# A change to a kernel

A Trainium2 kernel in raw Bass. Each change is traced through the code before it is run; then its result is given, and at the end why.

## The inputs

From the reference program:

~~~python
D_MODEL = 1024
BATCH = 1
SEQ = 256
DEPTH = 1
DEC_BATCH = 1
DEC_SEQ = 1024
PAST_LEN = 128
N_ATT_HEADS = 16
N_KV_GROUPS = 4
ATT_HEAD_DIM = D_MODEL // N_ATT_HEADS
ATT_WIDTH = N_ATT_HEADS * ATT_HEAD_DIM
KV_WIDTH = N_KV_GROUPS * ATT_HEAD_DIM
WINDOW = 128
BLOCK = 128
N_MLSTM_HEADS = 4
MLSTM_WIDTH = D_MODEL
MLSTM_HEAD_DIM = MLSTM_WIDTH // N_MLSTM_HEADS
CHUNK = 128
FORGET_BIAS = 3.0
D_FF = 2816
CONV_WIDTH = 3
EPS = 1e-6
SPLIT_SIZES = (ATT_WIDTH, KV_WIDTH, KV_WIDTH,
               MLSTM_WIDTH, MLSTM_WIDTH, MLSTM_WIDTH, MLSTM_WIDTH,
               2 * N_MLSTM_HEADS, 2 * N_MLSTM_HEADS, 2 * D_MODEL)
IN_WIDTH = int(sum(SPLIT_SIZES))
SPLIT_POINTS = tuple(int(c) for c in np.cumsum(SPLIT_SIZES)[:-1])
kernel_name = "hybrid_bidir_mlstm_swa_encoder"
F32 = jnp.float32
_drawn_inputs = setup_inputs
def setup_inputs(seed: int = 0) -> dict:
    key = jax.random.key(seed)
    ks = jax.random.split(key, 20)
    nrm = lambda k, shape, s: jax.random.normal(k, shape, F32) * s
    gain = lambda k, n: 1.0 + nrm(k, (DEPTH, n), 0.05)
    return {
        "x_prompt": nrm(ks[0], (BATCH, SEQ, D_MODEL), 1.0),
        "x_sample": nrm(ks[1], (DEC_BATCH, DEC_SEQ, D_MODEL), 1.0),
        "pre_mix_norm": gain(ks[2], D_MODEL),
        "w_in": nrm(ks[3], (DEPTH, D_MODEL, IN_WIDTH), D_MODEL ** -0.5),
        "b_in": nrm(ks[4], (DEPTH, IN_WIDTH), 0.02),
        "attn_sink": nrm(ks[5], (DEPTH, N_ATT_HEADS), 0.5),
        "mlstm_norm": gain(ks[6], MLSTM_WIDTH),
        "w_att_branch": nrm(ks[7], (DEPTH, ATT_WIDTH, D_MODEL), ATT_WIDTH ** -0.5),
        "w_mlstm_branch": nrm(ks[8], (DEPTH, MLSTM_WIDTH, D_MODEL), MLSTM_WIDTH ** -0.5),
        "w_out": nrm(ks[9], (DEPTH, D_MODEL, D_MODEL), D_MODEL ** -0.5),
        "post_mix_norm": gain(ks[10], D_MODEL),
        "pre_ffn_norm": gain(ks[11], D_MODEL),
        "w_ffn_up": nrm(ks[12], (DEPTH, D_MODEL, 2 * D_FF), D_MODEL ** -0.5),
        "ffn_conv_w": nrm(ks[13], (DEPTH, CONV_WIDTH, D_FF), CONV_WIDTH ** -0.5),
        "ffn_conv_b": nrm(ks[14], (DEPTH, D_FF), 0.02),
        "w_ffn_down": nrm(ks[15], (DEPTH, D_FF, D_MODEL), D_FF ** -0.5),
        "post_ffn_norm": gain(ks[16], D_MODEL),
    }
def setup_inputs(seed=0):
    import zlib
    import numpy as np
    out = dict(_drawn_inputs(seed))
    spreads = {}
    factors = {'attn_sink': 7.523, 'ffn_conv_b': 4.97}
    for name, (base, spread) in spreads.items():
        noise = np.random.default_rng([zlib.crc32(name.encode()), seed]).standard_normal(out[name].shape)
        drawn = base * np.exp(spread * noise) if base else spread * noise
        out[name] = __import__('jax').numpy.asarray(drawn.astype(out[name].dtype))
    for name, factor in factors.items():
        out[name] = (out[name] * factor).astype(out[name].dtype)
    return out
~~~

## The kernel

This version passes the check below. Parts that the changes do not touch are left out, as marked.

~~~python
import numpy as np
import concourse.bass as bass
from concourse import mybir
F32 = mybir.dt.float32
F32R = mybir.dt.float32r
ALU = mybir.AluOpType
ACT = mybir.ActivationFunctionType
AX = mybir.AxisListType
P = 128
D = 1024
KT = D // P
SEQ_A, SEQ_B = 256, 1024
T = SEQ_A + SEQ_B
# ... lines 14 to 20 left out
FT = FF // P
# ... lines 22 to 32 left out
M_UNITS, A_UNITS = 8, 7
# ... lines 34 to 39 left out
FRONT = 6
ITEMS = FT
BOTH = FT - FRONT
RING = 4
U_ITEM, U_DOWN = 2 * FRONT, 2 * FRONT + 2 * ITEMS
HT = FT // 2
PAIRS = KT // 2
BT = (T - SEQ_A) // 2
HALF = BT // 2
SUBS = [*range(FRONT // 2, HT), *range(FRONT // 2)]
SLICES = [(0, 3), (3, 6), (6, 9), (9, HT)]
DRING = 6
STEPS = PAIRS * len(SLICES)
U_END = U_DOWN + 2 * STEPS
S_POS = {"S2": 0, "S4": 1, "S3": 2, "S1": 3}
# ... lines 55 to 57 left out
AREA_1 = [(0, 3, 0), (3, 6, 11), (6, 8, 14), (8, HT, 3)]
AREA_2 = [(0, 3, 17), (3, 6, 22), (6, 8, 28), (8, HT, 25)]
SIDE_PIECES = [("fA", 0, 1, 0), ("fA", 1, 3, 1), ("B11", 0, 1, 11), ("B11", 1, 3, 12), ("B21", 0, 1, 14),
               ("B21", 1, 3, 15), ("fA", 3, 6, 3), ("B11", 3, 6, 17), ("B21", 3, 6, 22), ("fA", 6, 8, 6),
               ("fA", 8, HT, 8), ("B11", 6, 7, 28), ("B11", 7, 8, 25), ("B21", 6, 7, 29), ("B21", 7, 8, 20),
               ("B11", 8, HT, 30), ("B21", 8, 10, 26), ("B21", 10, HT, 21)]
N_FIRST = len(SIDE_PIECES)
for _n, (_, _name) in enumerate(DOWN):
    SIDE_PIECES += [(_name, *_p) for _p in (AREA_2 if _n in (1, 3) else AREA_1)]
# ... lines 67 to 82 stand in the diff
SQUARES = [("A", p) for p in range(PAIRS)] + [("C11", p) for p in range(PAIRS)]
SQUARES += [("C12", p) for p in range(PAIRS)] + [("C22", p) for p in range(PAIRS)]
# ... lines 85 to 92 left out
BLOCK_OF = {"P1": "A11", "P6": "S2", "P5": "S1", "P2": "A12", "P7": "S3", "P3": "S4", "P4": "A22"}
# ... lines 94 to 169 left out
def stored(c, i):
    front = sum(t % 2 == c for t in range(FRONT))
    items = sum(c in item_chunks(n) for n in range(i + 1))
    return 16 * (2 * front + (2 if c == 0 else 1) * items)
# ... lines 174 to 185 left out
def sums_done(n, step):
    return 4 * ITEMS + 2 * (n - FIRST_SUMS) + step
# ... lines 188 to 195 left out
def stored_rounds(r):
    return 16 * r
# ... lines 198 to 227 left out
    last = [("if", 0, 2)]
# ... lines 229 to 240 left out
    last = {}
# ... lines 242 to 246 left out
        last[bank] = (eng, count[eng])
# ... lines 248 to 250 left out
    return max(i for i, (u, _) in enumerate(BRANCH) if u == p % KT) + NBR * (p // KT)
# ... lines 252 to 257 left out
def build(nc, w, wdn, xt, cols, bvo, sink, outs):
# ... lines 259 to 266 left out
    s_d = nc.dram_tensor("weight_sum_scratch", (PAIRS, P, 4 * HT * P), F32).ap()
# ... lines 268 to 271 left out
    def at(name, off, shape, dt=F32):
        return nc.alloc_sbuf_tensor_at(name, shape, dt, offset=base + off)
# ... lines 274 to 322 left out
    r_f = at("r_f", 163904, [P, T])
    r_b = at("r_b", 169024, [P, T])
    r_m = at("r_m", 174144, [P, T])
# ... lines 326 to 329 left out
    r_rst = at("r_rst", 197312, [P, T])
# ... lines 331 to 367 left out
    res_a = [at(f"res_a{h}", SLOT_AT + m * 4096, [P, PAIRS, SEQ_A]) for h, m in enumerate((6, 16))]
    res_b2 = [at(f"res_b2{h}", SLOT_AT + m * 4096, [P, PAIRS, BT]) for h, m in enumerate((20, 30))]
    res_b1 = [[at(f"res_b1_0{h}", 196608 + 4096 * h, [P, PAIRS, HALF]) for h in range(2)],
              [at(f"res_b1_1{h}", SLOT_AT + m * 4096, [P, PAIRS, HALF]) for h, m in enumerate((6, 16))]]
    sq_y = [at("sq_y0", 204800, [P, BT]), at("sq_y1", SLOT_AT + 32 * 4096, [P, BT])]
    acc_y = {"A": at("acc_a", 206976, [P, BT]), "B2": at("acc_b2", 209024, [P, BT]),
             "B1": at("acc_b1", SLOT_AT + 32 * 4096 + 2048, [P, BT])}
    stage = at("stage", 206976, [P, 4, 2 * P])
    s_stage = {n: at(f"s_stage{n}", 35840, [P, 4, n * P]) for n in (2, 3)}
    D_AT = [(12288, 32768), (0, 20480), (3072, 23552), (6144, 26624), (9216, 29696), (15360, 41984)]
    du_h = [at(f"down_h{n}", h, [P, 6, P], F32R) for n, (h, _) in enumerate(D_AT)]
    du_l = [at(f"down_l{n}", lo, [P, 6, P], F32R) for n, (_, lo) in enumerate(D_AT)]
    du_raw = [at(f"down_raw{n}", lo, [P, 6, P]) for n, (_, lo) in enumerate(D_AT)]
    B_AT = [(3072, 23552), (14336, 39424), (29184, 8704)]
    blk_h = [at(f"block_h{n}", h, [P, HT, P], F32R) for n, (h, _) in enumerate(B_AT)]
    blk_l = [at(f"block_l{n}", lo, [P, HT, P], F32R) for n, (_, lo) in enumerate(B_AT)]
    blk_raw = [at(f"block_raw{n}", lo, [P, HT, P]) for n, (_, lo) in enumerate(B_AT)]
    ones = at("ones", 211552, [P, P])
    ps = nc.alloc_psum_tensor("ps", [P, 8, 512], F32)
    def sem(name):
        return nc.alloc_semaphore(name)
    s_unit = [sem(f"unit_landed{k}") for k in range(SLOTS)]
    s_split = sem("unit_split")
# ... lines 391 to 403 left out
    s_wh = sem("unit_hi_by_scalar")
# ... lines 405 to 407 left out
    s_bvo = sem("bias_vo_landed")
# ... lines 409 to 419 stand in the diff
    p_w = sem("inter_rows_stored")
# ... lines 421 to 494 left out
    s_f = [sem("f_stored0"), sem("f_stored1")]
    fr_b12 = sem("front_last_use_of_b12")
    w_sum = sem("w_sums")
# ... lines 498 to 503 left out
    d_lo = sem("side_piece_lo")
# ... lines 505 to 511 stand in the diff
    s_out = sem("out_stored")
# ... lines 513 to 523 left out
    def side_tile(name, u, part):
        _, a, b, m = SIDE_PIECES[PIECE_OF[(name, u)][0]]
        return slots[(m, b - a)][:, u - a, part]
    def load_token_round(eng, m, r):
        for k in range(2):
            src = f_d[2 * SUBS[m] + k, :, SEQ_A:T].rearrange("p (h r t) -> p h r t", h=2, r=2)
            eng.dma_start(stage[:, 2 * k:2 * k + 2], src[:, :, r]).then_inc(s_tl, 16)
    def store_token_round(eng, m, r):
        eng.dma_start(t_d[m, r].rearrange("p (k t) -> p k t", k=4), stage[:]).then_inc(s_tst, 16)
# ... lines 533 to 591 left out
        return sum(updates(d, n) for n in range(i + 1))
# ... lines 593 to 601 left out
    with ctx_block as block:
        @block.sync
        def _(sp):
# ... lines 605 to 644 left out
            m_first = [lambda k=k: load(lambda hh: m_unit(0, k), 0) for k in range(M_UNITS)]
# ... lines 646 to 652 left out
            load_x(2)
            sp.dma_start(bias_vo[:], bvo[0:1, :].to_broadcast([P, 2 * DH])).then_inc(s_bvo, 16)
# ... lines 655 to 667 stand in the diff
            for q, rows in ((0, r_li), (1, r_f), (2, r_m), (3, r_b)):
                for d in range(2):
# ... lines 670 to 804 left out
            def load_down(d):
# ... lines 806 to 810 left out
                sp.dma_start(du_raw[d % DRING][:, 0:2 * (b - a)].rearrange("p k c -> p (k c)"),
                             wdn[p, 1 - top, :, 2 * a * P:2 * b * P]).then_inc(s_unit[d % SLOTS], 16)
# ... lines 813 to 817 left out
            def store_first(t, buf, n):
                sp.wait_ge(c_f, n + 1)
                sp.dma_start(f_d[t, :, 0:256], cv[buf][:, 0:256]).then_inc(s_f[buf], 16)
                sp.dma_start(f_d[t, :, 256:F0], cv[buf][:, 257:F0 + 1]).then_inc(s_f[buf], 16)
            def store_f(i):
                for c in item_chunks(i):
                    if c == 0:
                        store_first(item_tile(i), 0, conv_of(i, 0))
                    else:
                        sp.wait_ge(c_f, conv_of(i, 1) + 1)
                        sp.dma_start(f_d[item_tile(i), :, F0:T], cv[1][:, 0:F1]).then_inc(s_f[1], 16)
            def load_piece(n):
# ... lines 830 to 839 left out
                if name in T_POS:
                    at_pos = slice(HALF * T_POS[name], HALF * T_POS[name] + HALF)
                    for r in range(2):
                        sp.dma_start(slots_raw[(m, b - a)][:, :, 1, HALF * r:HALF * r + HALF],
# ... lines 844 to 846 left out
                t0 = SEQ_A + BT * (name == "B22")
# ... lines 848 to 876 stand in the diff
                name = DOWN[q][0]
                if bl > 2:
                    sp.wait_ge(s_used, ffn_used(U_END + bl - 3))
                src, parts, pos = (wdn[p, 1], 2, 1) if name == "A22" else (s_d[p], 4, S_POS[name])
                for a, b, n in ((0, 9, 3), (9, HT, 2)):
                    sp.dma_start(blk_raw[bl % 3][:, a:b].rearrange("p (s k) c -> p s (k c)", k=n),
# ... lines 883 to 912 left out
            for i in range(ITEMS):
                if i:
                    store_f(i - 1)
                if i == BOTH:
                    sp.wait_ge(s_f[0], stored(0, BOTH - 1))
                    sp.wait_ge(s_f[1], stored(1, -1))
# ... lines 919 to 947 left out
            store_f(ITEMS - 1)
            sp.wait_ge(s_f[1], stored(1, ITEMS - 1))
# ... lines 950 to 952 left out
            for n in range(4, STEPS):
                load_down(2 * n)
                load_down(2 * n + 1)
            sp.wait_ge(s_tst, stored_rounds(len(ROUNDS) + len(ROUNDS_LATE)))
            sp.wait_ge(s_used, ffn_used(U_DOWN + 2 * STEPS - 7))
# ... lines 958 to 964 stand in the diff
            sp.wait_ge(s_used, ffn_used(U_DOWN + 2 * STEPS - 2))
# ... lines 966 to 968 left out
            sp.wait_ge(s_used, ffn_used(U_DOWN + 2 * STEPS - 1))
# ... lines 970 to 999 left out
        def _(pool):
# ... lines 1001 to 1012 left out
            def take(unit_of, h):
# ... lines 1014 to 1022 left out
                last.then_inc(s_split, 1)
# ... lines 1024 to 1029 left out
            def take_rest(n):
# ... lines 1031 to 1035 left out
                last.then_inc(s_split, 1)
            def take_low(n):
                pool.wait_ge(s_wh, n)
# ... lines 1039 to 1042 left out
                last.then_inc(s_split, 1)
# ... lines 1044 to 1049 left out
            nc.gpsimd.tensor_tensor(unit_h[:, 0, :, low], unit_raw[:, 0, :, low], unit_h[:, 0, :, low].bitcast(F32),
                                    ALU.subtract).then_inc(s_split, 1)
# ... lines 1052 to 1123 left out
            def unit_lo(j, kts=KT):
                slot = ffn_slot(j)
                pool.wait_ge(s_wh, M_UNITS + (j if j < U_ITEM else j - 2 * ITEMS) + 1)
# ... lines 1127 to 1131 left out
                last.then_inc(s_split, 1)
# ... lines 1133 to 1148 left out
            def item_lo(i):
                for n, name in enumerate(BLOCKS if i else BLOCKS_FIRST):
                    if i >= BOTH and n == 0:
                        continue
                    if n < 2:
                        pool.wait_ge(w_sum, 4 * i + 3)
                    if name == "S2":
                        pool.wait_ge(w_sum, 4 * i + 4)
# ... lines 1157 to 1181 left out
            for i in range(ITEMS):
                item_lo(i)
            for d in range(2 * STEPS):
                a, b = slice_of(d // 2)
                pool.wait_ge(s_wh, M_UNITS + U_DOWN + d - 2 * ITEMS + 1)
                if d // 2 >= FIRST_SUMS:
                    pool.wait_ge(w_sum, sums_done(d // 2, 1 + d % 2))
                for k in range(0, 2 * (b - a), 2):
                    last = nc.gpsimd.tensor_tensor(du_l[d % DRING][:, k:k + 2], du_raw[d % DRING][:, k:k + 2],
                                                   du_h[d % DRING][:, k:k + 2].bitcast(F32), ALU.subtract)
# ... lines 1192 to 1203 stand in the diff
            for c in range(2):
                for n, k in enumerate(POOL_ADDS):
# ... lines 1206 to 1208 left out
        def unit_hi_ffn(act, j):
            if j < U_ITEM or U_DOWN <= j < U_END:
# ... lines 1211 to 1213 left out
                nc.scalar.activation(unit_h[:, slot, 0:k], unit_raw[:, slot, 0:k], ACT.Identity).then_inc(s_wh, 1)
        def halves_act(act):
# ... lines 1216 to 1260 left out
            def sums_hi(c, name):
                act.wait_ge(t_add, 2 * SIDE_SUMS.index((c, name)) + 2)
# ... lines 1263 to 1266 left out
            def second_hi(name):
                act.wait_ge(n_h2, KT + (4 if name == "B11" else KT))
                act.wait_ge(s_x1, 16 * KT)
                for q in (0, 2):
                    nc.scalar.activation(cmb[1][:, PART[name][0], q:q + 2], cmb_raw[1][:, RAW[name], q:q + 2],
                                         ACT.Identity).then_inc(t_hi, 1)
# ... lines 1273 to 1277 left out
            def gelu(n, buf, width):
                act.wait_ge(c_cv, n + 1)
                nc.scalar.activation(cv[buf][:, 0:width], cv[buf][:, 0:width], ACT.Gelu_apprx_tanh).then_inc(c_ge, 1)
            def front_a(t):
# ... lines 1282 to 1284 left out
                if t > 1:
                    act.wait_ge(c_cv, t - 1)
                    act.wait_ge(s_f[t % 2], 32 * (t // 2))
# ... lines 1288 to 1370 left out
            def item_hi(i, names):
                for name in names:
# ... lines 1373 to 1375 left out
                    else:
                        act.wait_ge(w_sum, 4 * i + {"S1": 1, "S3": 3, "S2": 2, "A12": 2, "S4": 4}[name])
                    hi, lo, raw = block_of(i, name)
                    nc.scalar.activation(hi, raw, ACT.Identity).then_inc(w_hi, 1)
# ... lines 1380 to 1382 left out
            def down_hi(d):
                a, b = slice_of(d // 2)
                act.wait_ge(s_unit[d % SLOTS], down_landed(d))
                nc.scalar.activation(du_h[d % DRING][:, 0:2 * (b - a)], du_raw[d % DRING][:, 0:2 * (b - a)], ACT.Identity
                                     ).then_inc(s_wh, 1)
            def piece_hi(n):
                _, a, b, m = SIDE_PIECES[n]
                k, landed = piece_landed(n)
                act.wait_ge(s_fl[k], landed)
                nc.scalar.activation(slots[(m, b - a)][:, :, 0], slots_raw[(m, b - a)][:, :, 1], ACT.Identity).then_inc(t_hi, 1)
# ... lines 1393 to 1398 left out
            for i in range(ITEMS):
# ... lines 1400 to 1433 left out
                for c in cs:
                    act.wait_ge(g_dve, item_dve(i, 2, c))
                    act.wait_ge(s_f[c], stored(c, i - 1))
                    middle_tap(conv_of(i, c), item_tile(i), c, (1, 3)[c], (W0, F1)[c])
                if i + 1 < ITEMS:
                    item_hi(i + 1, BLOCKS[6:])
                if i == ITEMS - 1:
                    down_hi(2)
                if BOTH <= i < ITEMS - 1:
# ... lines 1443 to 1448 stand in the diff
                stat = stat_of(g)
# ... lines 1450 to 1464 left out
                nc.scalar.activation(dst, src, ACT.Square).then_inc(q_sq[2], 1)
# ... lines 1466 to 1475 stand in the diff
                if p == 0:
                    act.wait_ge(c_f, conv_of(ITEMS - 1, 1) + 1)
                    act.wait_ge(s_f[1], stored(1, ITEMS - 1))
                nc.scalar.activation(k0[:, p], ps[:, bank + 4], ACT.Copy)
                nc.scalar.activation(ya[:, PAIRS + p], ps[:, bank + 2, 0:SEQ_A], ACT.Copy)
                nc.scalar.activation(ya[:, p], ps[:, bank, 0:SEQ_A], ACT.Copy).then_inc(g_act, 1)
# ... lines 1482 to 1506 stand in the diff
                    block_hi(0)
# ... lines 1508 to 1510 left out
                elif n == STEPS - 1:
                    block_hi(1)
                    piece_hi(N_FIRST + 6)
# ... lines 1514 to 1519 stand in the diff
            sides_at = {0: (7,), 5: (8, 9), 6: (10, 11), 9: (12, 13), 10: (14, 15), 13: (16, 17), 14: (18, 19)}
# ... lines 1521 to 1544 left out
        def _(act):
# ... lines 1546 to 1561 left out
            def x_hi(c):
                a, b = CHUNKS[c]
                for k in range(KT):
                    act.wait_ge(s_xn, c * KT + k + 1)
                    nc.scalar.activation(ht_h[:, k, a:b], xs[:, k, a:b], ACT.Identity).then_inc(s_xh, 1)
            def unit_hi(n):
                act.wait_ge(s_unit[n % SLOTS], 16 * (n // SLOTS + 1))
                nc.scalar.activation(unit_h[:, n % SLOTS], unit_raw[:, n % SLOTS], ACT.Identity).then_inc(s_wh, 1)
# ... lines 1570 to 1619 left out
            evac_m(2, 0)
            unit_hi(5)
# ... lines 1622 to 1628 stand in the diff
            evac_m(8, 0)
            unit_hi(8)
# ... lines 1631 to 1776 left out
            def evac_pt(j, h):
                act.wait_ge(a_t, lin(lambda k: NB * k + j + 1, h))
                for n in range(len(kblocks(j))):
                    nc.scalar.activation(prob_h[:, n], ps[:, TURN_BANK[n], :], ACT.Identity).then_inc(a_pt, 1)
            def split_keys(h):
                act.drain()
                act.wait_ge(a_avt, lin(lambda k: k + 1, h))
                nc.scalar.activation(kk_h[:, 0:SEQ_A], kk_t[:, 0:SEQ_A], ACT.Identity).then_inc(a_kh, 1)
            def split_other_keys():
                nc.scalar.activation(kk_h[:, SEQ_A:T], kk_t[:, SEQ_A:T], ACT.Identity).then_inc(a_kh, 1)
# ... lines 1787 to 1811 left out
            def ym_hi(c):
# ... lines 1813 to 1815 left out
                for k in range(KT):
                    nc.scalar.activation(yh[:, k, a:b], y_c[min(c, 1)][:, k], ACT.Identity).then_inc(b_hi, 1)
            def ya_hi(c):
# ... lines 1819 to 1821 left out
                for k in range(KT):
                    nc.scalar.activation(yh[:, k, a:b], y_c[c][:, k], ACT.Identity).then_inc(b_hi, 1)
# ... lines 1824 to 1890 left out
        def _(dve):
# ... lines 1892 to 1928 left out
            for c, (a, b) in enumerate(CHUNKS):
# ... lines 1930 to 1940 left out
                for k in range(KT + 1):
                    if k < KT:
                        V.scalar_tensor_tensor(xs[:, k, a:b], xs[:, k, a:b], colt[:, C_PRE + k:C_PRE + k + 1],
                                               ps[:, 2 + c, 0:b - a], ALU.mult, ALU.mult).then_inc(s_xn, 1)
# ... lines 1945 to 1951 left out
            V.memset(r_f[0:36], 0.0)
# ... lines 1953 to 1959 stand in the diff
            V.memset(r_rst[32:36].rearrange("p (c t) -> p c t", t=P)[:, :, P - 1:P], 0.0)
# ... lines 1961 to 1967 stand in the diff
            V.tensor_tensor_scan(r_b[0:4], r_rst[0:4], r_f[0:4], 0.0, ALU.mult, ALU.add)
            V.tensor_tensor_scan(r_b[32:36][:, ::-1], r_rst[32:36][:, ::-1], r_f[32:36][:, ::-1], 0.0,
                                 ALU.mult, ALU.add)
            for n, (a, b) in enumerate(((0, SEQ_A), (SEQ_A, T))):
                V.tensor_tensor_scan(r_m[0:4, a:b], r_f[0:4, a:b], r_li[0:4, a:b], 0.0, ALU.add, ALU.max)
                evac_vo(n, 0)
                V.tensor_tensor_scan(r_m[32:36, a:b][:, ::-1], r_f[32:36, a:b][:, ::-1],
                                     r_li[32:36, a:b][:, ::-1], 0.0, ALU.add, ALU.max)
            dve.drain()
            mch = r_m[:, :].rearrange("p (c t) -> p c t", t=P)
# ... lines 1978 to 1991 left out
            V.tensor_tensor(r_f[0:36].rearrange("p (c t) -> p c t", t=P), uch[0:36],
                            r_mp[0:36].unsqueeze(2).to_broadcast([36, NB, P]), ALU.add)
# ... lines 1994 to 2000 stand in the diff
                    V.tensor_copy(tokcol[:], ps[:, 2, 0:320].rearrange("p (q r) -> p q r", q=4)).then_inc(p_tc, 1)
                evac_vo(blk, 0)
            def weights(i, h):
# ... lines 2004 to 2007 left out
                V.tensor_tensor(ex[i % 2][:], ex[i % 2][:], kept, ALU.mult).then_inc(m_a, 1)
# ... lines 2009 to 2243 left out
            def h2_value(c, k):
# ... lines 2245 to 2248 left out
                V.scalar_tensor_tensor(out, x1[c][:, k].rearrange("p (s t) -> p s t", s=2),
                                       colt[:, C_PREFFN + k:C_PREFFN + k + 1],
                                       rs[c].rearrange("p (s t) -> p s t", s=2), ALU.mult, ALU.mult).then_inc(n_h2, 1)
# ... lines 2252 to 2292 left out
            def outer_taps(n, t, buf, at_a, width):
# ... lines 2294 to 2298 left out
                V.scalar_tensor_tensor(out, a_s[buf][:, at_a + 1:at_a + 1 + width],
                                       colt[:, C_CW + 2 * FT + t:C_CW + 2 * FT + t + 1], out,
                                       ALU.mult, ALU.add).then_inc(c_cv, 1)
            def gated_first(n, buf, g0, g1):
# ... lines 2303 to 2306 left out
                V.tensor_tensor(f[:, 321:640], f[:, 321:640], g1[:, 0:319], ALU.mult).then_inc(c_f, 1)
# ... lines 2308 to 2313 left out
            def block_sums(i):
# ... lines 2315 to 2322 left out
                V.tensor_tensor(x_raw[0][:], a21, a22, ALU.add).then_inc(w_sum, 1)
                dve.drain()
                V.tensor_tensor(x_raw[1][:], x_raw[0][:], a11, ALU.subtract).then_inc(w_sum, 1)
                V.tensor_tensor(a21, a11, a21, ALU.subtract).then_inc(w_sum, 1)
            def last_block_sum(i):
# ... lines 2328 to 2330 left out
                V.tensor_tensor(x_raw[2][:], block_of(i, "A12")[2], x_raw[1][:], ALU.subtract).then_inc(w_sum, 1)
# ... lines 2332 to 2415 left out
            def piece_lo(n):
                _, a, b, m = SIDE_PIECES[n]
# ... lines 2418 to 2425 stand in the diff
                    V.tensor_tensor(x22, x21, x22, ALU.add)
                    V.tensor_tensor(x21, x11, x21, ALU.subtract)
                    dve.drain()
                    V.tensor_tensor(x11, x22, x11, ALU.subtract)
                    dve.drain()
                    V.tensor_tensor(x12, x12, x11, ALU.subtract).then_inc(v_ts, 1)
                else:
                    V.tensor_tensor(x11, x12, x11, ALU.subtract)
                    V.tensor_tensor(x12, x22, x12, ALU.subtract)
                    dve.drain()
                    V.tensor_tensor(x22, x22, x11, ALU.subtract)
                    dve.drain()
                    V.tensor_tensor(x21, x21, x22, ALU.subtract).then_inc(v_ts, 1)
            def weight_sums(n):
                a, b = slice_of(n)
                ns = b - a
                bottom, top = du_raw[2 * n % DRING], du_raw[(2 * n + 1) % DRING]
# ... lines 2443 to 2454 stand in the diff
            def first_block_lo(i):
# ... lines 2456 to 2458 left out
            for i in range(ITEMS):
# ... lines 2460 to 2465 left out
                if i == ITEMS - 1:
# ... lines 2467 to 2471 left out
                if i + 1 < ITEMS:
                    block_sums(i + 1)
# ... lines 2474 to 2480 stand in the diff
                    second_sums_lo("T4")
# ... lines 2482 to 2495 left out
                if i + 1 < ITEMS:
                    last_block_sum(i + 1)
                for n in PIECES_LONE.get(i - BOTH, ()) if i < ITEMS - 1 else PIECES_LAST[1]:
                    piece_lo(n)
# ... lines 2500 to 2506 stand in the diff
                dve.drain()
                for c in cs:
# ... lines 2509 to 2511 left out
                    else:
                        dve.wait_ge(c_ge, n + 1)
                        f = cv[1]
                        V.tensor_tensor(f[:, 0:319], f[:, 0:319], kept_of(i, 0, 1)[:, 3:322], ALU.mult)
                        V.tensor_tensor(f[:, 319:641], f[:, 319:641], kept_of(i, 2, 1), ALU.mult).then_inc(c_f, 1)
            def add_square_y(q):
                dve.wait_ge(q_sq[2], SQUARES.index(q) + 1)
# ... lines 2519 to 2531 left out
            def c11_pair(p):
                dve.wait_ge(s_used, ffn_used(U_DOWN + 2 * len(SLICES) * (p + 1) - 1))
# ... lines 2534 to 2539 left out
            for n in range(STEPS):
                if n == 0:
                    for k in range(9, 15):
# ... lines 2543 to 2554 stand in the diff
                q, p = divmod(bl, PAIRS)
                if bl == 0:
# ... lines 2557 to 2579 left out
                dve.wait_ge(s_used, ffn_used(U_END + bl))
# ... lines 2581 to 2594 left out
            def last_part(n):
# ... lines 2596 to 2598 left out
                V.tensor_tensor(out, ps[:, LAST_BANK[(p, c)], 0:HALF], out, ALU.add).then_inc(g_dve, 1)
# ... lines 2600 to 2614 left out
        def _(pe):
# ... lines 2616 to 2635 left out
            def unit_group(kind, u, c, h, shift=0, before=None):
# ... lines 2637 to 2641 left out
                if c == 0:
                    pe.wait_ge(s_split, lin(lambda k: unit(k + shift, u) + 1, h))
# ... lines 2644 to 2646 left out
            def vo_group(blk, h, shift=0):
# ... lines 2648 to 2651 left out
                if blk == 0 and h + shift == 0:
                    pe.wait_ge(s_wh, M_UNITS)
# ... lines 2654 to 2656 left out
                    pe.wait_ge(s_split, m_unit(0, 7) + 1)
# ... lines 2658 to 2661 left out
                if blk == 0:
                    pe.wait_ge(s_split, lin(lambda k: m_unit(k + shift, 7) + 1, h))
# ... lines 2664 to 2673 left out
            def if_group(c):
                a, b = CHUNKS[c]
                if c == 0:
                    pe.wait_ge(s_split, 1)
# ... lines 2678 to 2681 left out
                for g in BESIDE_IF[c]:
                    pe.wait_ge(s_split, m_unit(0, g // 3) + 1)
# ... lines 2684 to 2854 left out
            def branch_m(n):
# ... lines 2856 to 2859 left out
                if c < 2:
                    pe.wait_ge(s_split, U_B + B_MB + u + 1)
# ... lines 2862 to 2869 left out
            def branch_a(n):
                u, c = BRANCH[n]
                a, b = CHUNKS[c]
                if c < 2:
                    pe.wait_ge(s_split, U_B + B_AB + u + 1)
# ... lines 2875 to 2923 left out
            for c in range(2):
                for k in range(KT):
# ... lines 2926 to 2934 left out
                    pe.wait_ge(s_split, U_B + B_OUT[c] + k + 1)
# ... lines 2936 to 2945 left out
            def unit_ready(j):
                pe.wait_ge(s_split, U_B + B_UP0 + ffn_used(j) - 2 * KT)
# ... lines 2948 to 2976 left out
            for t in range(FRONT):
# ... lines 2978 to 3001 left out
                elif t < FRONT - 1:
                    pe.wait_ge(s_split, U_B + B_UP0 + 2 * t + 2)
# ... lines 3004 to 3025 left out
            def side_ready(name, c):
                part = SIDE_OF[name]
                if part[0] == "B":
                    if c:
                        if part == "B11":
                            pe.wait_ge(v_lo, 1)
                        else:
                            pe.wait_ge(n_bl, 5 + ("B22", "B21").index(part) + 1)
                    return
                if c:
                    pe.wait_ge(v_lo, 1 + ("T2", "T1", "T3", "T4").index(part) + 1)
                elif part == "T3":
                    pe.wait_ge(n_bl, 5)
                else:
                    pe.wait_ge(n_hl, KT + ("T2", "T1", "T4").index(part) + 1)
            def product(i, name, c):
# ... lines 3042 to 3044 left out
                wh, wl, _ = block_of(i, BLOCK_OF[name])
# ... lines 3046 to 3051 left out
            for i in range(ITEMS):
                for name in products_of(i):
                    if i >= BOTH and name == "P1":
                        pe.wait_ge(v_lo, 5 + i - BOTH + 1)
                    else:
                        pe.wait_ge(w_lo, pairs_split(U_ITEM) + 7 * i - max(i - BOTH, 0) + (BLOCKS if i else BLOCKS_FIRST).index(BLOCK_OF[name])
# ... lines 3058 to 3080 left out
            for n in range(STEPS):
                p = n // len(SLICES)
                if n == 0:
                    pe.wait_ge(g_act, item_act(BOTH - 1, 2, 0))
                    pe.wait_ge(g_dve, item_dve(BOTH - 1, 3, 0))
                elif n == len(SLICES):
                    pe.wait_ge(g_act, item_act(ITEMS - 1, 2, 1))
                    pe.wait_ge(g_dve, item_dve(ITEMS - 1, 3, 1))
# ... lines 3089 to 3093 left out
                unit_ready(jb)
# ... lines 3095 to 3097 left out
                unit_ready(jt)
# ... lines 3099 to 3101 left out
                slice_tiles(n, jt, 0, ps[:, bank + 4], "B11", None, True, True)
                slice_tiles(n, jt, 1, ps[:, bank + 6], "B21", None, True, True).then_inc(s_used, 1)
# ... lines 3104 to 3111 stand in the diff
                                 side_tile(name, u, 1)[:, cols], first and u == 0, u == HT - 1)
                return ins
            def sum_y(acc, out, cols):
                for n, (a, b) in enumerate(cols):
                    ins = mm(out, ones[:], acc[:, a:b], start=n == 0, stop=n == len(cols) - 1)
                ins.then_inc(n_sum, 1)
            for bl in range(BLOCKS_DOWN - 2):
                q, p = divmod(bl, PAIRS)
# ... lines 3120 to 3143 left out
            for n in range(4):
# ... lines 3145 to 3149 left out
                down_block(BLOCKS_DOWN - PAIRS + p, ps[:, LAST_BANK[(p, c)], 0:HALF], True,
                           slice(HALF * c, HALF * c + HALF)).then_inc(s_used, 1)
# ... lines 3152 to 3248 left out
~~~

## The check

Each version is built for the chip and then run in the instruction-level simulator with its race detector on. The run must end, and the outputs must be finite and agree with the reference within bounds. A version can fail by a data race, a semaphore race, a deadlock, NaN or inf, wrong values, a read of memory that it has not written, or a refusal by the build. The simulator fills memory that was never written with NaN and refuses most reads of bytes that still belong to an earlier tile.

## Change 1, to the kernel above

~~~diff
--- before.py
+++ after.py
@@ -67,16 +67,21 @@
 PIECE_OF = {(_name, _u): (_i, _s + _u - _a) for _i, (_name, _a, _b, _s) in enumerate(SIDE_PIECES)
             for _u in range(_a, _b)}
 PIECE_SEMS = 3
-ROUNDS_AT = {(1, 0): ("S", 0, 2), (1, 1): ("S", 2, 3), (2, 0): ("S", 3, 5), (3, 1): ("S", 5, 6), (4, 0): ("S", 6, 8),
-             (5, 1): ("S", 8, 9)}
+ROUNDS_AT = {}
 for _m in range(BOTH // 2 - 1):
     ROUNDS_AT[(2 * _m + 2, 1)] = ("T", _m, 0)
     ROUNDS_AT[(2 * _m + 3, 0)] = ("T", _m, 1)
+_weights = [("S", p, a, min(a + 2, b)) for p in range(2) for a0, b in SLICES for a in range(a0, b, 2)]
+for _key in sorted((i, k) for i in range(1, BOTH) for k in range(2)):
+    if _key not in ROUNDS_AT and _weights:
+        ROUNDS_AT[_key] = _weights.pop(0)
+assert not _weights
 ROUND_KEYS = sorted(ROUNDS_AT)
 ROUNDS = [ROUNDS_AT[_k] for _k in ROUND_KEYS]
 ROUNDS_LATE = [("T", m, r) for m in range(BOTH // 2 - 1, HT) for r in range(2)]
-LATE_FIRST = 2
-FIRST_SUMS = 3
+LATE_FIRST = 1
+FIRST_SUMS = 2 * len(SLICES)
+PARTS = [(0, 6), (6, HT)]
 PIECES_LONE = {0: (0,), 1: (1,), 2: (2,), 3: (3,), 4: (4,)}
 PIECES_LAST = ((5,), (6,))
 LOADS_LONE = ((0, 1), (2, 3), (4, 5), (6,), ())
@@ -409,11 +414,9 @@
     s_os = [sem("o_stored0"), sem("o_stored1")]
     s_gs = [sem("gate_stored0"), sem("gate_stored1")]
     s_gd = [sem(f"late_gate_stored{k}") for k in range(3)]
-    p_z = sem("rows_zeroed")
+    p_row = sem("rows_zeroed_abs_args")
     p_in = sem("rows_split")
-    p_abs = sem("abs_f")
     p_ln = sem("softplus")
-    p_args = sem("row_args")
     p_out = sem("rows_stored")
     p_80 = sem("rows80_landed")
     p_exp = sem("rows80_exp")
@@ -505,7 +508,7 @@
     s_tl = sem("stage_landed")
     v_ts = sem("stage_sums")
     s_tst = sem("stage_stored")
-    s_sst = sem("weight_sums_stored")
+    s_sst = [sem("weight_sums_s1_s3_stored"), sem("weight_sums_s2_s4_stored")]
     e_y = sem("e_out_ready")
     e_yn = sem("e_normed_for_pool")
     e_yp = sem("e_out_ready_pool")
@@ -655,13 +658,13 @@
             m_first[4]()
             m_first[5]()
             sp.wait_ge(ev_dve, GROUPS[("if", 0, 2)][3])
-            sp.wait_ge(p_z, 1)
+            sp.wait_ge(p_row, 1)
             for d in range(2):
                 sp.dma_start(r_li[32 * d:32 * d + 4, :], r_if[4 * d:4 * d + 4, :]).then_inc(p_in, 16)
                 sp.dma_start(r_f[32 * d:32 * d + 4, :], r_if[8 + 4 * d:12 + 4 * d, :]).then_inc(p_in, 16)
             for k in range(6, M_UNITS):
                 m_first[k]()
-            sp.wait_ge(p_args, 1)
+            sp.wait_ge(p_row, 3)
             for d in range(2):
                 sp.dma_start(uw_d.rearrange("(r c) q t -> r q c t", c=NB)[4 * d:4 * d + 4, 0],
                              r_u[32 * d:32 * d + 4, :].rearrange("p (c t) -> p c t", t=P)).then_inc(p_out, 16)
@@ -848,29 +851,31 @@
                 src = f_d[first:2 * SUBS[b - 1] + 2:2, :, t0:t0 + BT]
                 sp.dma_start(slots_raw[(m, b - a)][:, :, 1], src.rearrange("u p t -> p u t")).then_inc(s_fl[k], 16)
             def load_round(r):
-                kind, a, b = ROUNDS[r]
+                kind, n, a = ROUNDS[r][:3]
                 if r == 0:
                     sp.wait_ge(q_acc[1], 2 * (KT - 1))
                 else:
                     sp.wait_ge(s_tst, stored_rounds(r))
                 if kind == "T":
                     for c in range(2):
-                        sp.wait_ge(s_f[c], stored(c, 2 * a + 1))
-                    load_token_round(sp, a, b)
+                        sp.wait_ge(s_f[c], stored(c, 2 * n + 1))
+                    load_token_round(sp, n, a)
                     return
+                b = ROUNDS[r][3]
                 a0, b0 = slice_around(a)
                 for k in range(2):
                     sp.dma_start(stage[:, 2 * k:2 * k + 2, 0:(b - a) * P],
-                                 wdn[0, k, :, 2 * a0 * P:2 * b0 * P].rearrange("p (b c) -> p b c", b=2)
+                                 wdn[n, k, :, 2 * a0 * P:2 * b0 * P].rearrange("p (b c) -> p b c", b=2)
                                  [:, :, (a - a0) * P:(b - a0) * P]).then_inc(s_tl, 16)
             def store_round(r):
-                kind, a, b = ROUNDS[r]
+                kind, n, a = ROUNDS[r][:3]
                 sp.wait_ge(v_ts, r + 1)
                 if kind == "T":
-                    store_token_round(sp, a, b)
+                    store_token_round(sp, n, a)
                     return
+                b = ROUNDS[r][3]
                 a0, b0 = slice_around(a)
-                sp.dma_start(s_d[0, :, 4 * a0 * P:4 * b0 * P].rearrange("p (q c) -> p q c", q=4)
+                sp.dma_start(s_d[n, :, 4 * a0 * P:4 * b0 * P].rearrange("p (q c) -> p q c", q=4)
                              [:, :, (a - a0) * P:(b - a0) * P], stage[:, :, 0:(b - a) * P]).then_inc(s_tst, 16)
             def load_block(bl):
                 q, p = divmod(bl, PAIRS)
@@ -958,7 +963,8 @@
             for n in range(N_FIRST, N_FIRST + 3):
                 load_piece(n)
             sp.wait_ge(s_used, ffn_used(U_DOWN + 2 * STEPS - 5))
-            sp.wait_ge(s_sst, 16 * (STEPS - FIRST_SUMS))
+            for k in range(2):
+                sp.wait_ge(s_sst[k], 16 * (STEPS - FIRST_SUMS))
             load_block(0)
             for n in range(N_FIRST + 3, N_FIRST + 6):
                 load_piece(n)
@@ -1192,12 +1198,13 @@
                 last.then_inc(s_split, 1)
             for bl in range(BLOCKS_DOWN):
                 n = bl % 3
-                pool.wait_ge(s_wh, M_UNITS + U_END + bl - 2 * ITEMS + 1)
-                for a in range(0, HT, 2):
-                    b = min(a + 2, HT)
-                    last = nc.gpsimd.tensor_tensor(blk_l[n][:, a:b], blk_raw[n][:, a:b], blk_h[n][:, a:b].bitcast(F32),
-                                                   ALU.subtract)
-                last.then_inc(s_split, 1)
+                for k, (a0, b0) in enumerate(PARTS):
+                    pool.wait_ge(s_wh, M_UNITS + U_END + 2 * bl + k - 2 * ITEMS + 1)
+                    for a in range(a0, b0, 2):
+                        b = min(a + 2, b0)
+                        last = nc.gpsimd.tensor_tensor(blk_l[n][:, a:b], blk_raw[n][:, a:b],
+                                                       blk_h[n][:, a:b].bitcast(F32), ALU.subtract)
+                    last.then_inc(s_split, 1)
             for k in range(PAIRS, KT):
                 pool.wait_ge(e_yn, k - PAIRS + 1)
                 nc.gpsimd.tensor_tensor(y_of(1, k), y_of(1, k), res_of(1, k), ALU.add).then_inc(e_yp, 1)
@@ -1443,6 +1450,7 @@
                     keep_p1(i + 1)
                 for c in cs:
                     gelu(conv_of(i, c), c, (W0, F1)[c])
+            down_hi(3)
             nc.scalar.preload_act_table_set("natural_log_exp_and_others")
             def rstd_down(g):
                 act.wait_ge(n_sum, 5 + g)
@@ -1466,10 +1474,10 @@
             def block_hi(bl):
                 n = bl % 3
                 act.wait_ge(s_unit[n], block_landed(bl))
-                nc.scalar.activation(blk_h[n][:], blk_raw[n][:], ACT.Identity).then_inc(s_wh, 1)
+                for a, b in PARTS:
+                    nc.scalar.activation(blk_h[n][:, a:b], blk_raw[n][:, a:b], ACT.Identity).then_inc(s_wh, 1)
             piece_hi(7)
             piece_hi(8)
-            down_hi(3)
             def keep_pair(p):
                 bank = p % 2
                 act.wait_ge(s_used, ffn_used(U_DOWN + 2 * len(SLICES) * (p + 1) - 1))
@@ -1482,25 +1490,18 @@
             late = {0: range(9, 15), 1: range(15, N_FIRST), 13: range(N_FIRST, N_FIRST + 3)}
             def store_sums(n):
                 p, (a, b) = n // len(SLICES), slice_of(n)
-                act.wait_ge(w_sum, sums_done(n, 2))
-                act.dma_start(s_d[p, :, 4 * a * P:4 * b * P], s_stage[b - a][:].rearrange("p q c -> p (q c)")
-                              ).then_inc(s_sst, 16)
+                for k in range(2):
+                    act.wait_ge(w_sum, sums_done(n, k + 1))
+                    q = 2 - 2 * k
+                    act.dma_start(s_d[p, :, 4 * a * P + q * (b - a) * P:4 * a * P + (q + 2) * (b - a) * P],
+                                  s_stage[b - a][:, q:q + 2].rearrange("p q c -> p (q c)")).then_inc(s_sst[k], 16)
             for n in range(STEPS):
                 r = n - LATE_FIRST
                 if n and n % len(SLICES) == 0:
                     keep_pair(n // len(SLICES) - 1)
-                if 0 <= r < len(ROUNDS_LATE):
-                    act.wait_ge(v_ts, len(ROUNDS) + r + 1)
-                    store_token_round(act, *ROUNDS_LATE[r][1:])
                 if n + 2 < STEPS:
                     down_hi(2 * (n + 2))
                     down_hi(2 * (n + 2) + 1)
-                if 0 <= r + 1 < len(ROUNDS_LATE):
-                    m = ROUNDS_LATE[r + 1][1]
-                    act.wait_ge(s_tst, stored_rounds(len(ROUNDS) + r + 1))
-                    for c in range(2):
-                        act.wait_ge(s_f[c], stored(c, 2 * m + 1))
-                    load_token_round(act, *ROUNDS_LATE[r + 1][1:])
                 if FIRST_SUMS <= n + 2 < STEPS:
                     store_sums(n + 2)
                 if n == STEPS - 2:
@@ -1514,6 +1515,15 @@
                 else:
                     for k in late.get(n, ()):
                         piece_hi(k)
+                if 0 <= r < len(ROUNDS_LATE):
+                    act.wait_ge(v_ts, len(ROUNDS) + r + 1)
+                    store_token_round(act, *ROUNDS_LATE[r][1:])
+                if 0 <= r + 1 < len(ROUNDS_LATE):
+                    m = ROUNDS_LATE[r + 1][1]
+                    act.wait_ge(s_tst, stored_rounds(len(ROUNDS) + r + 1))
+                    for c in range(2):
+                        act.wait_ge(s_f[c], stored(c, 2 * m + 1))
+                    load_token_round(act, *ROUNDS_LATE[r + 1][1:])
             keep_pair(PAIRS - 1)
             act.drain()
             act.wait_ge(s_tst, stored_rounds(len(ROUNDS) + len(ROUNDS_LATE)))
@@ -1622,7 +1632,7 @@
             unit_hi(6)
             evac_m(5, 0)
             unit_hi(7)
-            act.wait_ge(p_abs, 1)
+            act.wait_ge(p_row, 2)
             nc.scalar.activation(r_b[0:36], r_b[0:36], ACT.Exp, scale=-1.0)
             act.drain()
             nc.scalar.activation(r_b[0:36], r_b[0:36], ACT.Ln, bias=1.0).then_inc(p_ln, 1)
@@ -1953,7 +1963,7 @@
             V.memset(r_m[0:36], 0.0)
             V.memset(r_mp[0:36], 0.0)
             dve.drain()
-            V.memset(r_rst[0:36], 1.0).then_inc(p_z, 1)
+            V.memset(r_rst[0:36], 1.0).then_inc(p_row, 1)
             if_sum(2)
             dve.drain()
             V.memset(r_rst[0:4].rearrange("p (c t) -> p c t", t=P)[:, :, 0:1], 0.0)
@@ -1961,7 +1971,7 @@
             dve.wait_ge(p_in, 64)
             V.tensor_scalar(r_f[0:36], r_f[0:36], FORGET_BIAS, None, ALU.add)
             dve.drain()
-            V.scalar_tensor_tensor(r_b[0:36], r_f[0:36], -1.0, r_f[0:36], ALU.mult, ALU.max).then_inc(p_abs, 1)
+            V.scalar_tensor_tensor(r_b[0:36], r_f[0:36], -1.0, r_f[0:36], ALU.mult, ALU.max).then_inc(p_row, 1)
             dve.wait_ge(p_ln, 1)
             V.scalar_tensor_tensor(r_f[0:36], r_f[0:36], 0.0, r_b[0:36], ALU.min, ALU.subtract)
             dve.drain()
@@ -1994,7 +2004,7 @@
             V.tensor_tensor(r_b[0:36].rearrange("p (c t) -> p c t", t=P),
                             r_li[0:36].rearrange("p (c t) -> p c t", t=P),
                             ulast[0:36].unsqueeze(2).to_broadcast([36, NB, P]), ALU.add)
-            V.tensor_scalar(r_m[0:36], r_m[0:36], -1.0, None, ALU.mult).then_inc(p_args, 1)
+            V.tensor_scalar(r_m[0:36], r_m[0:36], -1.0, None, ALU.mult).then_inc(p_row, 1)
             for blk in range(3, NB):
                 if blk == COLS_AT:
                     dve.wait_ge(p_col, 1)
@@ -2418,8 +2428,9 @@
                 dve.wait_ge(t_hi, piece_hi_done(n))
                 V.tensor_tensor(slots[(m, b - a)][:, :, 1], slots_raw[(m, b - a)][:, :, 1],
                                 slots[(m, b - a)][:, :, 0].bitcast(F32), ALU.subtract).then_inc(d_lo, 1)
-            def stage_sums(kind, a, b, n):
-                width = (b - a) * P if kind == "S" else HALF
+            def stage_sums(r, n):
+                kind = r[0]
+                width = (r[3] - r[2]) * P if kind == "S" else HALF
                 dve.wait_ge(s_tl, 32 * n)
                 x11, x12, x21, x22 = (stage[:, k, 0:width] for k in range(4))
                 if kind == "S":
@@ -2443,12 +2454,14 @@
                 for d in (2 * n, 2 * n + 1):
                     dve.wait_ge(s_unit[d % SLOTS], down_landed(d))
                 if n > FIRST_SUMS:
-                    dve.wait_ge(s_sst, 16 * (n - FIRST_SUMS))
+                    dve.wait_ge(s_sst[0], 16 * (n - FIRST_SUMS))
                 def at_pos(name):
                     return s_stage[ns][:, S_POS[name]].rearrange("p (k c) -> p k c", c=P)
                 V.tensor_tensor(at_pos("S1"), bottom[:, 0:ns], bottom[:, ns:2 * ns], ALU.add)
                 V.tensor_tensor(at_pos("S3"), top[:, 0:ns], bottom[:, 0:ns], ALU.subtract).then_inc(w_sum, 1)
                 dve.drain()
+                if n > FIRST_SUMS:
+                    dve.wait_ge(s_sst[1], 16 * (n - FIRST_SUMS))
                 V.tensor_tensor(at_pos("S2"), at_pos("S1"), top[:, 0:ns], ALU.subtract)
                 dve.drain()
                 V.tensor_tensor(at_pos("S4"), top[:, ns:2 * ns], at_pos("S2"), ALU.subtract).then_inc(w_sum, 1)
@@ -2474,7 +2487,7 @@
                     if i + 1 >= BOTH:
                         first_block_lo(i + 1)
                 if (i, 0) in ROUNDS_AT:
-                    stage_sums(*ROUNDS_AT[(i, 0)], ROUND_KEYS.index((i, 0)) + 1)
+                    stage_sums(ROUNDS_AT[(i, 0)], ROUND_KEYS.index((i, 0)) + 1)
                 if i == 0:
                     first_sums_lo("T4")
                     front_f(5)
@@ -2500,7 +2513,7 @@
                 for c in cs:
                     outer_taps(conv_of(i, c), item_tile(i), c, (1, 3)[c], (W0, F1)[c])
                 if (i, 1) in ROUNDS_AT:
-                    stage_sums(*ROUNDS_AT[(i, 1)], ROUND_KEYS.index((i, 1)) + 1)
+                    stage_sums(ROUNDS_AT[(i, 1)], ROUND_KEYS.index((i, 1)) + 1)
                 for c in cs:
                     dve.wait_ge(g_done, product_done(i, "P4", c))
                     V.tensor_tensor(kept_of(i, 0, c), ps[:, BANK_OF["P4"] + c, 0:SIDE[c]], kept_of(i, 0, c), ALU.add).then_inc(g_dve, 1)
@@ -2543,12 +2556,12 @@
                         piece_lo(k)
                 if n and n % len(SLICES) == 0:
                     c11_pair(n // len(SLICES) - 1)
-                if 0 <= n - LATE_FIRST < len(ROUNDS_LATE):
-                    stage_sums(*ROUNDS_LATE[n - LATE_FIRST], len(ROUNDS) + n - LATE_FIRST + 1)
                 if FIRST_SUMS <= n + 2 < STEPS:
                     weight_sums(n + 2)
                 for k in late.get(n, ()):
                     piece_lo(k)
+                if 0 <= n - LATE_FIRST < len(ROUNDS_LATE):
+                    stage_sums(ROUNDS_LATE[n - LATE_FIRST], len(ROUNDS) + n - LATE_FIRST + 1)
             c11_pair(PAIRS - 1)
             sides_at = {0: (7,), 5: (8, 9), 6: (10, 11), 9: (12, 13), 10: (14, 15), 13: (16, 17), 14: (18, 19)}
             for bl in range(BLOCKS_DOWN - 2):
@@ -3104,8 +3117,10 @@
             def down_block(bl, out, first, cols=slice(0, BT)):
                 n = bl % 3
                 name = DOWN[bl // PAIRS][1]
-                unit_ready(U_END + bl)
                 for u in range(HT):
+                    for k in range(2):
+                        if u == PARTS[k][0]:
+                            unit_ready(U_END + 2 * bl + k)
                     if bl % PAIRS == 0:
                         side_piece(name, u)
                     ins = triple(out, blk_h[n][:, u], blk_l[n][:, u], side_tile(name, u, 0)[:, cols],
~~~

### Trace

1. The hunks, in order.
 - Constants: `ROUNDS_AT` is built from token rounds and 14 weight rounds; `LATE_FIRST` 2→1; `FIRST_SUMS` 3→8; new `PARTS`.
 - Semaphores: `p_z`, `p_abs`, `p_args` merge into `p_row`.
 - `s_sst` becomes a pair.
 - SP row waits use `p_row` 1 and 3.
 - `load_round`/`store_round` take a pair index `n` for `wdn` and `s_d`.
 - SP waits on both `s_sst` before `load_block(0)`.
 - Pool splits each down block into two parts on `s_wh`, `s_split`.
 - ACT: `down_hi(3)` moves ahead of the table preload; `block_hi` makes two activations.
 - `store_sums` makes two DMAs out of `s_stage`; late rounds move to the end of a step.
 - ACT and DVE rows use `p_row` 2, 1, 3.
 - DVE `stage_sums` takes the tuple.
 - DVE `weight_sums` waits on `s_sst[0]`, then on `s_sst[1]`.
 - DVE late rounds move to the end of a step.
 - PE `down_block` waits per part.

2. Round table. `HT` is 11, `BOTH` 16. Token rounds m=0..6 take (2,1),(3,0) up to (14,1),(15,0), which is 14 keys. Weight rounds per pair: slice (0,3) gives a=0,2; (3,6) gives 3,5; (6,9) gives 6,8; (9,11) gives 9. That is 7 per pair, 14 for two. Keys with i=1..15 number 30, so 16 are free and `assert not _weights` holds. `len(ROUNDS)` is 28. Widths are at most 2P=256 columns, which `stage` holds. The placement lines in SP's item loop are left out; the S,T,T,S key pattern of items 1..5 is simply continued.

3. Do the rounds cover every weight sum no longer made in the steps? `FIRST_SUMS = 8` leaves steps 8..15, p=2 and 3, to `weight_sums`. The rounds write `s_d[n]` for n=0 and 1 over all of units 0..10. Coverage is complete. The s_d offset `4*a0*P` with `(a - a0) * P` inside each of four quarters matches the layout that `load_block` reads.

4. `p_row`: all three increments are on DVE, in program order: memset (1), abs (2), args (3). SP waits 1 and 3, ACT waits 2. The args increment cannot precede `p_ln`, which follows ACT's wait for 2. Each wait has one meaning.

5. Late rounds: `ROUNDS_LATE` holds m=7..10, 8 rounds. ACT at n=0 has r=-1, loads round 0 after `s_tst` reaches 16·28; at n=1 it waits `v_ts` 29 and stores. DVE at n=1 has `s_tl` target 32·29. Last trip is n=8. Could the new order cycle? ACT runs store_sums, pieces, late store; DVE runs weight_sums, pieces, late sums. The orders agree, so no cycle appears in printed lines.

6. Block parts: Pool waits `M_UNITS + U_END + 2*bl + k - 2*ITEMS + 1`; `block_hi` gives two `s_wh` increments per block. Pool gives two `s_split` per block, and PE asks `U_END + 2 * bl + k` at u=0 and u=6. The PARTS (0,6),(6,11) agree. `s_used` remains one per block for the blocks that `load_block` waits for, so `ffn_used(U_END + bl - 3)` keeps its meaning. `down_hi(3)` keeps its place in the `s_wh` order, since only the table preload, which raises nothing, and `piece_hi` calls, which raise `t_hi`, lay between.

7. `sums_done(n, step)` = 88+2(n-8)+step. At n=8, step 1 is 89 and the increment comes on S3. S1 precedes it on DVE, and the Trainium skill states VectorE is strict FIFO. `store_sums` k=0 sends q=2,3, which by `S_POS` are S3 and S1. k=1 sends q=0,1: S2 and S4, after step 2. Values and DRAM columns are right. Both semaphores end at 16·8=128, which is what SP awaits.

8. Reuse of `s_stage`. Is the split wait enough? The code is
 `if n > FIRST_SUMS: dve.wait_ge(s_sst[0], 16 * (n - FIRST_SUMS))`, writes to S1 and S3, then `dve.wait_ge(s_sst[1], ...)`, then S2 and S4.
 With equal `ns` the S3,S1 half and the S2,S4 half are disjoint. But `s_stage = {n: at(f"s_stage{n}", 35840, [P, 4, n * P]) for n in (2, 3)}` puts two shapes at one base. For ns=3 a position is 1536 bytes: S2 0..1536, S4 1536..3072, S3 3072..4608, S1 4608..6144. For ns=2 a position is 1024 bytes: S2 0..1024, S4 1024..2048, S3 2048..3072, S1 3072..4096.

9. Trips. n=8→9 and 9→10 are ns=3 to 3: disjoint halves, closed by the two waits. n=10 is slice (6,9), ns=3; n=11 is slice (9,11), ns=2. At n=11 DVE waits `s_sst[0]` ≥ 48, the S3,S1 store of n=10. It then writes the new S3 at bytes 2048..3072. The k=1 DMA of n=10 reads S2,S4 at bytes 0..3072, and its completion is `s_sst[1]` = 48, awaited only after that write. The new S1 at 3072..4096 lies in the half already covered. So the S3 write overlaps 1024 bytes per partition of the old S4 with no wait between.

10. Does another wait order it? Both DMAs come from ACT, k=0 first, and the Trainium skill's DMA page says completion is not FIFO per issuing engine; besides, k=0's completion says nothing of a DMA issued after it. DVE's other waits before n=11 are `s_unit` for d=22,23 and, at step 8, `s_tl` for late round 7, whose load depends on `s_tst` and `s_f`. None implies `s_sst[1]`. SP's only printed wait on `s_sst` comes before `load_block(0)`, after all `load_down` calls. The waits at the head of `load_down` are left out; nothing printed there touches `s_sst`. The old single semaphore waited for all four positions.

11. Other transition: n=11→12 (ns 2→3). New S3,S1 at 3072..6144 against the old k=1 range 0..2048: disjoint. New S2,S4 at 0..3072 against old S3 2048..3072: `s_sst[0]` was already awaited. Safe. n=14→15 repeats the fault of step 9.

12. Pool reads: `du_l` overwrites `du_raw` after `sums_done(d // 2, 1 + d % 2)`; bottom is last read by S3 (step 1), top by S4 (step 2). Closed.

13. Weighing. The counts, the round table and the `p_row` merge close. The one fault is the write-after-read on `s_stage` at n=11 and again at n=15: DVE's S3 write against the ACT-issued store of the previous S4. It is a missing order on every schedule, so the race detector should report it in the down steps. Forecast: a data race in SBUF.

Verdict before the run: it fails with a data race (chance of passing: 5 in 100).

### Result

The version failed with a data race.

~~~text
RaceCondition: Single-core race (core 0)
WRITE(s_stage2_216) without proper synchronization with prior op READ(s_stage3_217) that updates weight_sums_s2_s4_stored to 48, but this WRITE only waited on weight_sums_s2_s4_stored >= 32. The prior op is SDMA packets on HWDGE queue of Activation (qActDynamicHW) engines 0,1,2,3,4,5,6,7,8,9,10,11,12,13,14,15 (#197 on engine 0).
Prior Instruction I-7209 : ACT DMACopy wait:S[w_sums]>=94 out=[dt.float32@weight_sum_scratch_set+1444864:[[5632, 128], [1, 768]]] in=[dt.float32@s_stage3_217_set:[[1536, 128], [1, 768]]] queue=qActDynamicHW mode=Copy oob_is_err=True cce_op=AluOpType.bypass single_packet=False ant_dge_precooked=True  update:S[weight_sums_s2_s4_stored]+=16
Current Instruction I-12122 : DVE TensorTensor out=[dt.float32@s_stage2_216_set+512:[[1024, 128], [1, 256]]] in=[dt.float32@down_raw5_235_set:[[768, 128], [1, 256]], dt.float32@down_raw4_234_set:[[768, 128], [1, 256]]] op=AluOpType.subtract  update:S[w_sums]++1
~~~

## Trying a fix

Step 9 found it: the current instruction writes S3 of `s_stage2` at +512 elements, while I-7209 may still read S4 of `s_stage3`; DVE has awaited only 32 of 48. Aligning both shapes' half boundary at byte 3072 restores the disjointness the split needs, at n=15 too.

~~~diff
--- before.py
+++ after.py
@@ -379,5 +379,5 @@
              "B1": at("acc_b1", SLOT_AT + 32 * 4096 + 2048, [P, BT])}
     stage = at("stage", 206976, [P, 4, 2 * P])
-    s_stage = {n: at(f"s_stage{n}", 35840, [P, 4, n * P]) for n in (2, 3)}
+    s_stage = {n: at(f"s_stage{n}", 35840 + 1024 * (3 - n), [P, 4, n * P]) for n in (2, 3)}
     D_AT = [(12288, 32768), (0, 20480), (3072, 23552), (6144, 26624), (9216, 29696), (15360, 41984)]
     du_h = [at(f"down_h{n}", h, [P, 6, P], F32R) for n, (h, _) in enumerate(D_AT)]
~~~

`s_stage2` now holds S2 and S4 at bytes 1024..3072 and S3 and S1 at 3072..5120, inside the 6144 bytes of `s_stage3`. Each semaphore then guards one fixed half across every width change, and no new space or count arises. No wait is added, so no cycle can form. The remaining risk is a second fault in the moved late rounds or split blocks, whose left-out lines cannot be checked. Chance of passing: 86 in 100.

The patched version passed the check.

The check passed, so the message is gone and steps 11 and 15 raise none; the patched version was not run on a chip. The patch cures the fault. It moves the base of `s_stage2` by 1024 bytes, so the halves of both widths meet at byte 3072. Both waits, both stores and the overlap that change 1 wanted stay. The forecast's concern about the late rounds and the split blocks did not come true in simulation.

## Why change 1 failed

When a reuse wait is split per half, the waits before each write must cover every earlier store that reads bytes the write overlaps, also where that store used another shape. This follows from the byte ranges in the code. The unchanged kernel was protected because DVE waited, before writing S1, for one store of all four positions.

A chip could be harmed: nothing orders DVE behind that DMA, and a late read could put step 11's S3 into `s_d` as S4. Not run.

The trace in hindsight. Steps 8 and 9 decided it and hold: the byte ranges of both widths, then the trip from step 10 to step 11 of the down loop. The trace's step 10 leaned on left-out lines at the head of `load_down` and did not list DVE's `s_used` wait in `c11_pair(1)`; the message settles that no wait covered the store. Step 2 left the placement of SP's rounds in unseen lines. The patched version keeps the round table, so the result leaves no failure there in simulation. The repeat at n=15, named in step 11, follows by the same arithmetic; the failing run stopped before showing it. The trace named no second kind of fault, and the passing run shows none.

To carry over. When one reuse wait is split per half of a buffer that aliases tiles of several sizes at one base, compute each half's byte range for every size and check every size transition in the loop, here three units to two.
